# A change to a kernel

A Trainium2 kernel in raw Bass. Each change is traced through the code before it is run; then its result is given, and at the end why.

## The inputs

From the reference program:

~~~python
D_MODEL = 1024
BATCH = 1
SEQ = 1024
DEPTH = 1
DEC_BATCH = 8
DEC_SEQ = 1
PAST_LEN = 8192
PAGE_SIZE = 128
H_RET = 8
DK_RET = 64
DV_RET = 64
RET_WIDTH = H_RET * DV_RET
RET_CHUNK = 128
RET_ROPE_BASE = 10000.0
H_ATT = 8
HD_ATT = 64
ATT_WIDTH = H_ATT * HD_ATT
ATT_ROPE_THETA = 500000.0
ROT_DIMS = HD_ATT // 4
DILATIONS = ((128, 1), (512, 4), (2048, 16))
WINDOW_MAX = 2048
Q_BLOCK = 128
MIX_WIDTH = RET_WIDTH + ATT_WIDTH
PROJ_WIDTH = 4 * RET_WIDTH + 3 * ATT_WIDTH
PROJ_SPLITS = (RET_WIDTH, 2 * RET_WIDTH, 3 * RET_WIDTH, 4 * RET_WIDTH,
               4 * RET_WIDTH + ATT_WIDTH, 4 * RET_WIDTH + 2 * ATT_WIDTH)
D_FF = 2816
CONV_W = 3
PLE_DIM = 256
LN_EPS = 1e-5
ALPHA = (2 * DEPTH) ** 0.25
BETA = (8 * DEPTH) ** -0.25
kernel_name = "hymba_retnet_dilated_convffn_step"
_drawn_inputs = setup_inputs
def setup_inputs(seed: int = 0) -> dict:
    key = jax.random.key(seed)
    ks = jax.random.split(key, 22)
    f32 = jnp.float32
    win_buf = min(WINDOW_MAX, PAST_LEN)
    two_f = 2 * D_FF
    def nrm(k, shape, scale):
        return jax.random.normal(k, shape, f32) * scale
    return {
        'x_prompt': nrm(ks[0], (BATCH, SEQ, D_MODEL), 1.0),
        'x_sample': nrm(ks[1], (DEC_BATCH, DEC_SEQ, D_MODEL), 1.0),
        'cache_k_win': nrm(ks[2], (DEPTH, DEC_BATCH, win_buf, H_ATT, HD_ATT), 1.0),
        'cache_v_win': nrm(ks[3], (DEPTH, DEC_BATCH, win_buf, H_ATT, HD_ATT), 1.0),
        'state_ret': nrm(ks[4], (DEPTH, DEC_BATCH, H_RET, DK_RET, DV_RET), 0.5),
        'state_conv': nrm(ks[5], (DEPTH, DEC_BATCH, CONV_W - 1, two_f), 1.0),
        'p_prompt': nrm(ks[6], (DEPTH, BATCH, SEQ, PLE_DIM), 1.0),
        'p_sample': nrm(ks[7], (DEPTH, DEC_BATCH, DEC_SEQ, PLE_DIM), 1.0),
        'ln_in_g': 1.0 + nrm(ks[8], (D_MODEL,), 0.02),
        'ln_in_b': nrm(ks[9], (D_MODEL,), 0.02),
        'w_in': nrm(ks[10], (DEPTH, D_MODEL, PROJ_WIDTH), D_MODEL ** -0.5),
        'w_out': nrm(ks[11], (DEPTH, MIX_WIDTH, D_MODEL), BETA * MIX_WIDTH ** -0.5),
        'ln1_g': 1.0 + nrm(ks[12], (DEPTH, D_MODEL), 0.02),
        'ln1_b': nrm(ks[13], (DEPTH, D_MODEL), 0.02),
        'w_up': nrm(ks[14], (DEPTH, D_MODEL, two_f), D_MODEL ** -0.5),
        'conv_w': nrm(ks[15], (DEPTH, CONV_W, two_f), CONV_W ** -0.5),
        'conv_b': nrm(ks[16], (DEPTH, two_f), 0.02),
        'w_down': nrm(ks[17], (DEPTH, D_FF, D_MODEL), BETA * D_FF ** -0.5),
        'w_ple_gate': nrm(ks[18], (DEPTH, D_MODEL, D_MODEL), D_MODEL ** -0.5),
        'w_ple_proj': nrm(ks[19], (DEPTH, PLE_DIM, D_MODEL), BETA * PLE_DIM ** -0.5),
        'ln2_g': 1.0 + nrm(ks[20], (DEPTH, D_MODEL), 0.02),
        'ln2_b': nrm(ks[21], (DEPTH, D_MODEL), 0.02),
    }
def setup_inputs(seed=0):
    import zlib
    import numpy as np
    out = dict(_drawn_inputs(seed))
    spreads = {}
    factors = {'ln1_g': 2.824, 'ln1_b': 2.692, 'conv_b': 6.469, 'ln2_g': 2.943, 'ln2_b': 2.748}
    for name, (base, spread) in spreads.items():
        noise = np.random.default_rng([zlib.crc32(name.encode()), seed]).standard_normal(out[name].shape)
        drawn = base * np.exp(spread * noise) if base else spread * noise
        out[name] = __import__('jax').numpy.asarray(drawn.astype(out[name].dtype))
    for name, factor in factors.items():
        out[name] = (out[name] * factor).astype(out[name].dtype)
    return out
~~~

## The kernel

This version passes the check below. Parts that the changes do not touch are left out, as marked.

~~~python
from contextlib import ExitStack
import numpy as np
import concourse.bass as bass
from concourse import mybir
F32 = mybir.dt.float32
F16 = mybir.dt.float16
ALU = mybir.AluOpType
ACT = mybir.ActivationFunctionType
AX_X = mybir.AxisListType.X
ds = bass.ds
P = 128
D = 1024
SEQ = 1024
NB = 8
NT = SEQ // P
KD = D // P
H = 8
E = 64
# ... lines 19 to 23 left out
NCH = D_FF // P
# ... lines 25 to 29 left out
UNSCALE = 1.0 / (S_ACT * S_W)
ATT_SCALE = E ** -0.5
NEG = -1e30
BASE = 4
PASSES = ((0, 0), (0, 1), (1, 0))
Q_ORDER = [(h, q) for h in range(2) for q in (7, 3, 6, 2, 5, 1, 4, 0)]
# ... lines 36 to 42 stand in the diff
        stage = ["all"]
        def sb(stack, name, shape, dt=F32):
            return stack.enter_context(nc.sbuf_tensor(f"{stage[0]}_{name}", shape, dt))
        own, before = [], []
        def sems(names):
            made = [nc.alloc_semaphore(name=f"{stage[0]}_{n}") for n in names.split()]
            own.extend(made)
            return made
        def count_from_base(pool):
            for s in own:
                pool.sem_inc(s, BASE)
# ... lines 54 to 72 left out
        PS = outer.enter_context(nc.psum_tensor("PS", [P, 8, 512], F32))
        HRES = sb(outer, "HRES", [P, NT + 1, D])
        HT = sb(outer, "HT", [P, 2, KD, SEQ + NB], F16)
        M = (PS[:, 0:2], PS[:, 2:4])
# ... lines 77 to 83 left out
        WS = sb(outer, "WS", [P, 2, 2, KD, 512], F16)
# ... lines 85 to 96 left out
        with ExitStack() as st:
# ... lines 98 to 104 left out
            (const_in, stats_done, aggr_done, var_ready, rstd_ready, xn_ready, gained,
             h_ready, h_copied, turned, hi_ready, lo_ready, w_free, whi, tab_in) = sems(
                "const_in stats_done aggr_done var_ready rstd_ready xn_ready gained "
                    "h_ready h_copied turned hi_ready lo_ready w_free whi tab_in")
            stats_seen, = sems("stats_seen")
            CRAW = sb(st, "CRAW", [P, 4, P])
            SRAW = sb(st, "SRAW", [P, 2 * NB, P])
            par_in, par_turned = sems("par_in par_turned")
            x_in = sems("x_in0 x_in1 x_in2")
            w_in_s = sems("w_in_s0 w_in_s1")
            with nc.Block() as block:
                @block.sync
                def _(sp):
                    sp.sem_inc(w_free, 2)
# ... lines 119 to 129 left out
                    for j, v in ((0, ln_in_g), (1, ln_in_b)):
                        sp.dma_start(LNP[:, j], v.rearrange("(a n) -> a n", a=1).broadcast_to([P, D])).then_inc(const_in, 16)
                    sp.dma_start(IDENT[:], c_ident).then_inc(const_in, 16)
# ... lines 133 to 150 left out
                def _(dve):
                    nc.vector.memset(EPSC[:], -0.5).then_inc(stats_seen, 1)
                    def stats(t, u, n, sem, count):
                        dve.wait_ge(sem, BASE + count)
# ... lines 155 to 157 left out
                        dve.sem_inc(stats_seen, 1)
                        nc.vector.bn_aggr(MV[:n, u], BST[:n, u].rearrange("p a b -> p (a b)")).then_inc(aggr_done, 1)
                        dve.wait_ge(aggr_done, BASE + t + 1)
                        nc.vector.tensor_scalar(VE[:n, u:u + 1], MV[:n, u, 1:2], EPS, None, ALU.add).then_inc(var_ready, 1)
# ... lines 162 to 168 left out
                    def low(t, n, b):
                        dve.wait_ge(hi_ready, BASE + t + 1)
                        nc.vector.scalar_tensor_tensor(
                            HT[:, 1, :, ds(t * P, n)], PS[:, b:b + 2].rearrange("p b (k n) -> p (b k) n", k=4)[:, :, :n],
                            S_ACT, HT[:, 0, :, ds(t * P, n)], ALU.mult, ALU.subtract).then_inc(lo_ready, 1)
# ... lines 174 to 203 left out
                def _(pool):
# ... lines 205 to 210 left out
                    def shift(t, u, n):
# ... lines 212 to 214 left out
                        nc.gpsimd.tensor_tensor(HS[:n, u], XN[:n, u], LNP[:n, 1], ALU.add).then_inc(h_ready, 1)
# ... lines 216 to 226 left out
                def _(pe):
                    pe.wait_ge(const_in, BASE + 48)
                    def turn(t, u, n):
                        pe.wait_ge(h_ready, BASE + t + 1)
                        for k in range(KD):
                            last = nc.tensor.transpose(PS[:, 2 * u + k // 4, (k % 4) * P:(k % 4) * P + n],
                                                       HS[:n, u, k * P:(k + 1) * P], IDENT[:n, :n])
                        last.then_inc(turned, 1)
                    turn(0, 0, P)
                    turn(1, 1, P)
                    with pe.Fori(0, NT // 2 - 1) as i:
                        for u in range(2):
                            pe.wait_ge(lo_ready, BASE + 2 * i + u + 1)
                            turn(2 * i + u + 2, u, P)
                    pe.wait_ge(lo_ready, BASE + NT - 1)
# ... lines 242 to 278 left out
        with ExitStack() as st:
# ... lines 280 to 299 left out
            (z_ready, z_turned, v_ready, halves, rotated, qkt_ready, qg_ready, kg_ready, scored, sd_ready,
             out_ready, stats, stats_seen, aggr, var_ready, rstd_ready, state_ready, normed, r_ready, r_turned, rhi,
             rlo, pe_go, zs_out, w_free, whi, state_zero) = sems(
# ... lines 303 to 305 left out
            w_in_s = sems("w_in_s0 w_in_s1")
# ... lines 307 to 328 left out
            with nc.Block() as block:
                @block.sync
                def _(sp):
                    sp.sem_inc(w_free, 2)
                    def body(sp, p, last):
                        for c in range(4):
                            sp.wait_ge(w_free, BASE + 4 * p + c + 1)
                            for k in range(2):
                                if last:
                                    sp.dma_start(STG[:, c % 2, k, 0:384].rearrange("p (j n) -> p j n", j=3),
                                                 w_in_v[:, 2 * c + k, 4:7, 0, :]).then_inc(w_in_s[c % 2], 16)
                                else:
                                    sp.dma_start(STG[:, c % 2, k].rearrange("p (j n) -> p j n", j=4),
                                                 w_in_v[:, 2 * c + k, 0:4, p + 1, :]).then_inc(w_in_s[c % 2], 16)
                        sp.wait_ge(rotated, BASE + 18 * p + 18)
                        sp.wait_ge(v_ready, BASE + 9 * p + 9)
                        sp.dma_start(scratch[0:4, :, ds(p * P, P)].rearrange("j b n -> b j n"),
                                     ZS[:NB].rearrange("b (j n) -> b j n", j=4)).then_inc(zs_out, 16)
# ... lines 347 to 354 left out
                def _(pe):
                    def body(pe, p, kind):
                        slot = p % 2
                        for s in range(nsteps(kind)):
                            if kind != "after":
# ... lines 360 to 366 left out
                                if s == NT:
                                    pe.sem_inc(pe_go, 1)
# ... lines 369 to 411 left out
                def _(act):
                    def body(act, p, kind):
                        cols = 384 if kind == "last" else 512
                        for s in range(nsteps(kind)):
                            if kind != "after":
                                act.wait_ge(halves, BASE + 18 * p + 2 * s + 2)
                                if s < NT:
                                    if kind != "first":
                                        act.wait_ge(out_ready, BASE + 8 * (p - 1) + s + 1)
                                        act.wait_ge(r_ready, BASE + 8 * (p - 1) + s + 1)
                                    nc.scalar.activation(V[:, s], Z(s)[:, 256:384], ACT.Copy, scale=UNSCALE)
                                    nc.scalar.activation(G[:, s], Z(s)[:, 384:512], ACT.Silu, scale=UNSCALE).then_inc(v_ready, 1)
                                else:
                                    act.wait_ge(zs_out, BASE + 16 * p)
                                    nc.scalar.activation(ZS[:NB, 256:384], Z(s)[:NB, 256:384], ACT.Copy, scale=UNSCALE)
                                    nc.scalar.activation(ZS[:NB, 384:512], Z(s)[:NB, 384:512], ACT.Silu,
                                                         scale=UNSCALE).then_inc(v_ready, 1)
                            q, t = tile_at(s, 1, p, kind)
                            if t is not None:
                                act.wait_ge(z_turned, BASE + 8 * q + t + 1)
                                act.wait_ge(scored, BASE + 8 * q + t - 1)
                                act.wait_ge(qg_ready, BASE + 8 * q + t - 1)
                                nc.scalar.activation(QKT[:, t % 2], TB, ACT.Copy).then_inc(qkt_ready, 1)
                            q, t = tile_at(s, 4, p, kind)
                            if t is not None:
                                act.wait_ge(r_turned, BASE + 8 * q + t + 1)
                                nc.scalar.activation(MT[:, 0, q, t * P:(t + 1) * P], RB, ACT.Copy, scale=S_ACT).then_inc(rhi, 1)
                            if s in (1, 3, 5, 7) and kind != "after":
                                c = s // 2
                                act.wait_ge(w_in_s[c % 2], BASE + 64 * p + 32 * (c // 2) + 32)
                                if c == 0:
                                    act.wait_ge(z_ready, BASE + 9 * p)
                                nc.scalar.activation(WS[:, (p + 1) % 2, 0, 2 * c:2 * c + 2, 0:cols], STG[:, c % 2, :, 0:cols],
                                                     ACT.Copy, scale=S_W).then_inc(whi, 1)
                    staggered(body)(act)
                @block.vector
                def _(dve):
# ... lines 449 to 462 left out
                    def body(dve, p, kind):
# ... lines 464 to 533 left out
        with ExitStack() as st:
# ... lines 535 to 559 left out
            with nc.Block() as block:
                @block.sync
                def _(sp):
# ... lines 563 to 565 left out
                    def body(sp, p, last):
                        for c in range(0 if last else 4):
                            sp.wait_ge(w_free, BASE + 4 * p + c + 1)
                            for k in range(2):
                                sp.dma_start(STG[:, c % 2, k, 0:384].rearrange("p (j n) -> p j n", j=3),
                                             w_in_v[:, 2 * c + k, 4:7, p + 1, :]).then_inc(w_in_s[c % 2], 16)
                        for k in range(KD if last else 0):
                            sp.wait_ge(w_free, BASE + 4 * p + k + 1)
                            sp.dma_start(STG[:, k % 2], w_out[0, k * P:(k + 1) * P].rearrange("p (c n) -> p c n", c=2)).then_inc(w_in_s[k % 2], 16)
                        sp.wait_ge(rotated, BASE + 18 * p + 18)
                        for j, pr, sm in ((1, kwin_p, kwin_s), (2, vwin_p, vwin_s)):
                            cols = slice(j * P, (j + 1) * P)
                            sp.dma_start(pr.rearrange("a b (t p) h e -> p (a b t) (h e)", p=P)[:, :, ds(p * P, P)],
                                         QKV[:, 0:NT, cols]).then_inc(out_st, 16)
                            sp.dma_start(sm.rearrange("a b t h e -> (a b t) (h e)")[:, ds(p * P, P)],
                                         QKV[:NB, NT, cols]).then_inc(out_st, 16)
                        sp.dma_start(scratch[4:7, :, ds(p * P, P)].rearrange("j b n -> b j n"),
                                     QKV[:NB, NT].rearrange("b (j n) -> b j n", j=3)).then_inc(out_st, 16)
# ... lines 584 to 587 left out
                def _(pool):
                    count_from_base(pool)
                    def body(pool, p, last):
                        pool.wait_ge(o_ready, BASE + NQ * p)
                        pool.wait_ge(copied, BASE + 9 * p + 8)
                        pool.sem_inc(pool_go, 1)
                        nc.gpsimd.tensor_scalar(V16[:, 0], QKV[:, 0:NT, 256:384], 1.0, None, ALU.mult).then_inc(v_hi, 1)
                        pool.wait_ge(v_hi, BASE + p + 1)
                        nc.gpsimd.tensor_tensor(V16[:, 1], QKV[:, 0:NT, 256:384], V16[:, 0], ALU.subtract).then_inc(v_lo, 1)
                    steps(body)(pool)
                @block.tensor
                def _(pe):
# ... lines 600 to 636 left out
                    def body(pe, p, kind):
                        slot = p % 2
                        if kind != "after":
                            pe.wait_ge(masked, BASE + NQ * p)
                            pe.wait_ge(w_free, BASE + 4 * p + 2)
                        for s in range(NT + 2):
                            if s <= NT and kind != "after":
                                n = P if s < NT else NB
                                if s >= 2:
                                    pe.wait_ge(rotated, BASE + 18 * p + 2 * s - 2)
                                if s == NT:
                                    pe.sem_inc(pe_go, 1)
                                for k in range(KD):
                                    for a, b in PASSES:
                                        mm = nc.tensor.matmul(Z[:n, s % 2, 0:384], HT[:, a, k, s * P:s * P + n],
                                                              WS[:, slot, b, k, 0:384], start=(k == 0 and (a, b) == (0, 0)),
                                                              stop=(k == KD - 1 and (a, b) == (1, 0)))
                                mm.then_inc(z_ready, 1)
                            t = s - 1
                            if 0 <= t < NT and kind != "after":
                                pe.wait_ge(rotated, BASE + 18 * p + 2 * t + 2)
                                pe.wait_ge(qkt_low, BASE + 8 * p + t)
                                for j in range(2):
                                    mm = nc.tensor.transpose(TB[:, j * P:(j + 1) * P], QKV[:, t, j * P:(j + 1) * P], IDENT[:])
                                mm.then_inc(z_turned, 1)
                            if kind != "first" and s < 4:
                                attend(NQ + s, p - 1)
                            if kind != "first" and s == 5:
                                pe.wait_ge(att_ready, BASE + NQ * p)
                                for t in range(NT):
                                    mm = nc.tensor.transpose(MB[:, t // 4, (t % 4) * P:(t % 4 + 1) * P], ATT[:, t], IDENT[:])
                                mm.then_inc(att_turned, 1)
                        if kind != "after":
                            for n in range(NQ):
                                attend(n, p)
                    staggered(body)(pe)
                @block.scalar
                def _(act):
# ... lines 675 to 699 left out
                    def body(act, p, kind):
                        last = kind == "last"
                        if kind != "after":
                            act.wait_ge(out_st, BASE + 80 * p)
                            act.wait_ge(v_lo, BASE + p)
                            act.wait_ge(scored, BASE + NQ * p)
                        for s in range(NT + 2):
                            if kind != "first" and s < 2:
                                attend(NQ + s, p - 1, False)
                            if kind != "first" and s == 6:
                                act.wait_ge(att_turned, BASE + p)
                                nc.scalar.activation(MT[:, 0, HP + p - 1, :], MB.rearrange("p b n -> p (b n)"), ACT.Copy,
                                                     scale=S_ACT).then_inc(mhi, 1)
                            if kind == "after":
                                continue
                            if s <= NT:
                                n = P if s < NT else NB
                                act.wait_ge(halves, BASE + 18 * p + 2 * s + 2)
                                nc.scalar.activation(QKV[:n, s], Z[:n, s % 2, 0:384], ACT.Copy, scale=UNSCALE).then_inc(copied, 1)
                            t = s - 1
                            if 0 <= t < NT:
                                act.wait_ge(z_turned, BASE + 8 * p + t + 1)
                                nc.scalar.activation(QKT[:, 0, :, t * P:(t + 1) * P], TB.rearrange("p (j n) -> p j n", j=2),
                                                     ACT.Copy).then_inc(qkt_ready, 1)
                            if kind in ("first", "middle") and s in (1, 3, 5, 7):
                                c = s // 2
                                act.wait_ge(w_in_s[c % 2], BASE + 64 * p + 32 * (c // 2) + 32)
                                nc.scalar.activation(WS[:, (p + 1) % 2, 0, 2 * c:2 * c + 2, 0:384], STG[:, c % 2, :, 0:384],
                                                     ACT.Copy, scale=S_W).then_inc(whi, 1)
                            if last and s in (1, 3, 5, 7):
                                split_out(s // 2)
                        if kind != "after":
                            for n in range(NQ):
                                attend(n, p, last)
                    staggered(body)(act)
                @block.vector
                def _(dve):
# ... lines 737 to 774 left out
                    def body(dve, p, kind):
                        last = kind == "last"
# ... lines 777 to 820 left out
        with ExitStack() as st:
# ... lines 822 to 865 left out
            with nc.Block() as block:
# ... lines 867 to 903 left out
                def _(pool):
# ... lines 905 to 924 left out
                    nc.gpsimd.tensor_tensor(OUTER[:, 0], OUTER[:, 0], OUTER[:, 1], ALU.add).then_inc(half_sums, 1)
# ... lines 926 to 930 left out
                def _(dve):
# ... lines 932 to 963 left out
                    nc.vector.tensor_scalar(VE[:R8], MV[:R8, 1:2], EPS, None, ALU.add).then_inc(var_ready, 1)
# ... lines 965 to 973 left out
                    for twice in range(2):
                        nc.vector.scalar_tensor_tensor(MIX[:R8, 1, twice], ROW[:R8, 6], SR[:R8, PAT * P:], AO[:R8], ALU.mult,
                                                       ALU.add).then_inc(att_done, 1)
# ... lines 977 to 992 left out
                def _(pe):
# ... lines 994 to 1015 left out
                    pe.sem_inc(pv_done, 1)
# ... lines 1017 to 1025 left out
        with ExitStack() as st:
# ... lines 1027 to 1037 left out
            (ln_in, whi, wlo, mixed, r_ready, stats, stats_go, aggr, var_ready, rstd_ready, xn_ready, gained,
             h1_ready, h1_kept, turned, hi_ready, lo_ready, p_turned, phi, plo, gated, embedded, sig_ready,
             e_ready, row_ready, pe_go, up_in, up_hi) = sems(
# ... lines 1041 to 1043 left out
            w_in_s = sems("w_in_s0 w_in_s1")
            p_in = sems("p_in0 p_in1 p_in2")
# ... lines 1046 to 1049 left out
            with nc.Block() as block:
                @block.sync
                def _(sp):
                    for j, v in ((0, ln1_g), (1, ln1_b)):
                        sp.dma_start(LNP[:, j], v.broadcast_to([P, D])).then_inc(ln_in, 16)
# ... lines 1055 to 1071 left out
                def _(pe):
                    def mix(t, u, n):
                        pe.wait_ge(r_ready, BASE + t - 1)
                        pe.sem_inc(pe_go, 1)
                        mix_product(u, n, t * P).then_inc(mixed, 1)
                    def turn(t, n):
                        pe.wait_ge(h1_ready, BASE + t + 1)
                        pe.wait_ge(lo_ready, BASE + t)
# ... lines 1080 to 1083 left out
                    def turn_p(t, u, n, sem, count):
                        pe.wait_ge(sem, BASE + count)
# ... lines 1086 to 1089 left out
                    def embed(t, u, n, between=None):
                        pe.wait_ge(lo_ready, BASE + t + 1)
                        pe.wait_ge(sig_ready, BASE + t)
                        pe.sem_inc(pe_go, 1)
# ... lines 1094 to 1101 left out
                        pe.sem_inc(pe_go, 1)
# ... lines 1103 to 1106 left out
                    pe.sem_inc(mixed, 2)
# ... lines 1108 to 1170 left out
                def _(pool):
                    count_from_base(pool)
                    pool.wait_ge(ln_in, BASE + 32)
                    def shift(t, n):
# ... lines 1175 to 1179 left out
                        nc.gpsimd.tensor_tensor(H1[:n], R[:n], LNP[:n, 1], ALU.add).then_inc(h1_ready, 1)
# ... lines 1181 to 1184 left out
                def _(dve):
# ... lines 1186 to 1189 left out
                    def norm(t, u, n):
                        dve.wait_ge(mixed, BASE + t + 1)
                        dve.wait_ge(h1_ready, BASE + t)
                        nc.vector.scalar_tensor_tensor(R[:n], HRES[:n, t], ALPHA / UNSCALE, M[u][:n].rearrange("p b n -> p (b n)"),
                                                       ALU.mult, ALU.add).then_inc(r_ready, 1)
# ... lines 1195 to 1198 left out
                        dve.sem_inc(stats_go, 1)
                        nc.vector.bn_aggr(MV[:n], BST[:n].rearrange("p a b -> p (a b)")).then_inc(aggr, 1)
                        dve.wait_ge(aggr, BASE + t + 1)
                        nc.vector.tensor_scalar(VE[:n], MV[:n, 1:2], EPS / UNSCALE ** 2, None, ALU.add).then_inc(var_ready, 1)
# ... lines 1203 to 1205 left out
                        dve.wait_ge(ln_in, BASE + 32)
                        nc.vector.tensor_tensor(R[:n], R[:n], LNP[:n, 0], ALU.mult).then_inc(gained, 1)
                    def low(t, n):
                        dve.wait_ge(hi_ready, BASE + t + 1)
                        nc.vector.scalar_tensor_tensor(HT[:, 1, :, ds(t * P, n)], TB.rearrange("p b (k n) -> p (b k) n", k=4)[:, :, :n],
                                                       S_ACT, HT[:, 0, :, ds(t * P, n)], ALU.mult, ALU.subtract).then_inc(lo_ready, 1)
# ... lines 1212 to 1215 left out
                    def add(t, n):
# ... lines 1217 to 1221 left out
                        nc.vector.scalar_tensor_tensor(HRES[:n, t], HRES[:n, t], ALPHA, R[:n], ALU.mult, ALU.add).then_inc(e_ready, 1)
# ... lines 1223 to 1240 left out
                    with dve.Fori(0, NT // 2 - 1) as i:
                        for u in range(2):
                            low_p(2 * i + u + 1, 1 - u, P)
                            add(2 * i + u, P)
                    low_p(NT - 1, 1, P)
                    add(NT - 2, P)
                    low_p(NT, 0, NB)
                    low(NT, NB)
                    add(NT - 1, P)
                    add(NT, NB)
# ... lines 1251 to 1253 left out
        GROUP = 6
        FULL = NCH // GROUP
        S_G = 8.0
        UNDOWN = 1.0 / (S_G * S_W)
        T = SEQ + NB
        T3 = T // 3
        assert T == 3 * T3 and T3 <= 512 and NB + 2 <= T3
        with ExitStack() as st:
            SU = sb(st, "SU", [P, 2, KD, 2 * P])
            SD = sb(st, "SD", [P, 2, D])
            WD = (WS[:, 1].rearrange("p a (k c) n -> p (a k) (c n)", c=2)[:, 0:GROUP], sb(st, "WD", [P, GROUP, D], F16))
            HG = sb(st, "HG", [P, 2, GROUP, T], F16)
            C = sb(st, "C", [P, 2, T + 2])
            CB = sb(st, "CB", [P, 2, NB])
            PRD = sb(st, "PRD", [P, T])
            UC = sb(st, "UC", [P, 2 + NB, 2 * NCH])
# ... lines 1270 to 1285 stand in the diff
            DB = (PS[:, 6:8], PS[:, 4:6])
            def U(x):
                return PS[:, 3 * x:3 * x + 3, 0:T3]
            def C_from(x, first):
                return C[:, x, first:first + T].rearrange("p (b n) -> p b n", b=3)
            def groups(eng, body):
                with eng.Fori(0, FULL) as g:
                    body(g, GROUP, False)
                body(FULL, NCH - GROUP * FULL, True)
            def chunk_loop(eng, g, n, last, body):
                if last:
                    for l in range(n):
                        body(GROUP * g + l, l % 2, l, l == n - 1)
                else:
                    with eng.Fori(0, n // 2) as i:
                        for u in range(2):
                            body(GROUP * g + 2 * i + u, u, 2 * i + u, False)
            def ln_tiles(eng, first, second):
# ... lines 1304 to 1308 left out
                first(NT - 1, 1, P)
                second(NT - 2, 0, P)
                first(NT, 0, NB)
# ... lines 1312 to 1322 stand in the diff
                    sp.sem_inc(su_free, 3)
# ... lines 1324 to 1329 stand in the diff
                            sp.wait_ge(su_free, BASE + c + 2)
                            for x in range(2):
                                sp.dma_start(SU[:, 1 - u, :, x * P:(x + 1) * P],
# ... lines 1333 to 1335 left out
                    groups(sp, lambda g, n, last: chunk_loop(sp, g, n, last, load))
                    with sp.Fori(0, NT // 2) as i:
                        for u in range(2):
                            sp.wait_ge(y_ready, BASE + 2 * i + u + 1)
                            sp.dma_start(y_prompt[0, ds((2 * i + u) * P, P)], Y[:, u]).then_inc(y_st[u], 16)
                    sp.wait_ge(last_read, BASE + 1)
                    sp.dma_start(conv_p[0, 0].rearrange("r (c f) -> c r f", f=P), UO[:2 * NCH, 0:2]).then_inc(y_out, 16)
                    sp.dma_start(conv_s[0, :, 1].rearrange("b (c f) -> c b f", f=P), UO[:2 * NCH, 2:]).then_inc(y_out, 16)
                    sp.wait_ge(y_ready, BASE + NT + 1)
                    sp.dma_start(y_sample[:, 0], Y[:NB, 0]).then_inc(y_out, 16)
                    sp.wait_ge(y_out, BASE + 16 * 4)
# ... lines 1347 to 1350 left out
                def _(pe):
                    def up(c, u, l, final):
                        for x, ready in ((0, a_ready), (1, g_ready)):
# ... lines 1354 to 1357 left out
                            pe.sem_inc(pe_go, 1)
# ... lines 1359 to 1365 left out
                    def down(g, n, last):
                        def part(t, u, rows, chunks):
                            for l in chunks:
                                for half in range(2):
                                    for a, b in PASSES:
                                        mm = nc.tensor.matmul(DB[u][:rows, half], HG[:, a, l, ds(t * P, rows)],
                                                              WD[b][:, l, half * 512:(half + 1) * 512],
                                                              start=(l == 0 and (a, b) == (0, 0)), stop=(l == n - 1 and (a, b) == (1, 0)))
                            return mm
                        def tile(count, t, u, rows):
                            pe.wait_ge(added, BASE + count - 1)
                            pe.sem_inc(pe_go, 1)
                            part(t, u, rows, range(n)).then_inc(downed, 1)
                        pe.wait_ge(lo_ready, BASE + GROUP * g + n - 1)
                        pe.wait_ge(sd_free, BASE + GROUP * g + n + 1)
                        pe.sem_inc(pe_go, 1)
                        part(0, 0, P, range(n - 1))
                        pe.wait_ge(conved, BASE + 2 * (GROUP * g + n))
                        pe.wait_ge(s_conved, BASE + 2 * (GROUP * g + n))
                        pe.sem_inc(pe_go, 1)
                        part(1, 1, P, range(n - 1))
                        pe.wait_ge(lo_ready, BASE + GROUP * g + n)
                        pe.wait_ge(sd_free, BASE + GROUP * g + n + 2)
                        pe.sem_inc(pe_go, 1)
                        for t in range(2):
# ... lines 1391 to 1409 stand in the diff
                @block.scalar
                def _(act):
                    def up_high(c, u):
# ... lines 1413 to 1415 left out
                    def step(c, u, l, final, g):
                        if not final:
                            up_high(c + 1, 1 - u)
                        for x, ready in ((0, a_ready), (1, g_ready)):
# ... lines 1420 to 1422 left out
                            ch = ds(c + x * NCH, 1)
                            nc.scalar.activation(C_from(x, 0), U(x), ACT.Identity, scale=CWS[:, 2, ch], bias=CW[:, 3, ch])
                            nc.scalar.activation(CB[:, x], U(x)[:, 2, T3 - NB:], ACT.Identity, scale=CWS[:, 2, ch],
# ... lines 1426 to 1432 stand in the diff
                        nc.scalar.activation(C[:, 1, 0:SEQ], C[:, 1, 0:SEQ], ACT.Gelu_apprx_tanh)
                        nc.scalar.activation(CB[:, 1], CB[:, 1], ACT.Gelu_apprx_tanh).then_inc(gelu_done, 1)
                        act.wait_ge(prod_ready, BASE + c + 1)
                        nc.scalar.activation(HG[:, 0, l], PRD[:], ACT.Copy).then_inc(hi_ready, 1)
                    groups(act, lambda g, n, last: chunk_loop(act, g, n, last, lambda c, u, l, f: step(c, u, l, f, g)))
                    act.wait_ge(last_turned, BASE + 1)
# ... lines 1439 to 1441 left out
                    mm.then_inc(last_read, 1)
                @block.gpsimd
                def _(pool):
                    count_from_base(pool)
                    def low(c, u, l, final):
# ... lines 1447 to 1453 stand in the diff
                    def shift(t, u, n):
                        pool.wait_ge(gained, BASE + t + 1)
                        pool.wait_ge(y_st[u], BASE + 8 * (t - u))
                        nc.gpsimd.tensor_tensor(Y[:n, u], HRES[:n, t], LNP[:n, 1], ALU.add).then_inc(y_ready, 1)
                    ln_tiles(pool, scale, shift)
                @block.vector
                def _(dve):
# ... lines 1461 to 1465 left out
                    def step(c, u, l, final):
                        if not final:
                            up_low(c + 1, 1 - u)
                        for x in range(2):
# ... lines 1470 to 1472 left out
                            nc.vector.scalar_tensor_tensor(C_from(x, 1), U(x), CWS[:, 1, ch], C_from(x, 1), ALU.mult, ALU.add).then_inc(tap1, 1)
                            nc.vector.scalar_tensor_tensor(CB[:, x].unsqueeze(2), ST[:, 1::2, ch], CW[:, 1, ch], CB[:, x].unsqueeze(2),
                                                           ALU.mult, ALU.add).then_inc(s_tap1, 1)
                            dve.wait_ge(tap1, BASE + 2 * c + x + 1)
                            nc.vector.scalar_tensor_tensor(C_from(x, 2), U(x), CWS[:, 0, ch], C_from(x, 2), ALU.mult, ALU.add).then_inc(conved, 1)
                            dve.wait_ge(s_tap1, BASE + 2 * c + x + 1)
                            nc.vector.scalar_tensor_tensor(CB[:, x].unsqueeze(2), ST[:, 0::2, ch], CW[:, 0, ch], CB[:, x].unsqueeze(2),
                                                           ALU.mult, ALU.add).then_inc(s_conved, 1)
                            if x == 0:
                                dve.wait_ge(dhi, BASE + c + 1)
                                nc.vector.scalar_tensor_tensor(WD[1][:, l, :], SD[:, u], S_W, WD[0][:, l, :], ALU.mult,
                                                               ALU.subtract).then_inc(sd_free, 1)
                        dve.wait_ge(gelu_done, BASE + c + 1)
                        dve.wait_ge(lo_ready, BASE + c)
                        nc.vector.scalar_tensor_tensor(PRD[:, SEQ:], CB[:, 0], S_G, CB[:, 1], ALU.mult, ALU.mult)
                        nc.vector.scalar_tensor_tensor(PRD[:, 0:SEQ], C[:, 0, 0:SEQ], S_G, C[:, 1, 0:SEQ], ALU.mult,
                                                       ALU.mult).then_inc(prod_ready, 1)
                    def add(count, t, u, n):
# ... lines 1491 to 1499 stand in the diff
                        dve.sem_inc(stats_go, 1)
                        for c in range(2):
                            nc.vector.bn_stats(BST[:n, u, c], HRES[:n, t, c * 512:(c + 1) * 512]).then_inc(stats, 1)
                        dve.wait_ge(stats, BASE + 2 * t + 2)
                        dve.sem_inc(stats_go, 1)
                        nc.vector.bn_aggr(MV[:n, u], BST[:n, u].rearrange("p a b -> p (a b)")).then_inc(aggr, 1)
                        dve.wait_ge(aggr, BASE + t + 1)
                        nc.vector.tensor_scalar(VE[:n, u:u + 1], MV[:n, u, 1:2], EPS, None, ALU.add).then_inc(var_ready, 1)
                    def norm(t, u, n):
                        dve.wait_ge(rstd_ready, BASE + t + 1)
                        nc.vector.tensor_scalar(HRES[:n, t], HRES[:n, t], MV[:n, u, 0:1], RSTD[:n, u:u + 1], ALU.subtract,
                                                ALU.mult).then_inc(xn_ready, 1)
                        dve.wait_ge(xn_ready, BASE + t + 1)
                        nc.vector.tensor_tensor(HRES[:n, t], HRES[:n, t], LNP[:n, 0], ALU.mult).then_inc(gained, 1)
                    def group(g, n, last):
                        chunk_loop(dve, g, n, last, step)
                        if last:
# ... lines 1517 to 1523 stand in the diff
def constants():
    f = np.float32
    def angles(pos, n_rot, base):
        half = n_rot // 2
        inv = (base ** (-np.arange(half, dtype=f) / f(half)).astype(np.float64)).astype(f)
        ang = (pos.astype(f)[:, None] * inv[None, :]).astype(np.float64)
        return np.stack([np.cos(ang), np.sin(ang)], 1)
    pos = np.concatenate([np.arange(SEQ), np.full(P, PAST)])
    rope_ret = (angles(pos, E, 10000.0) * UNSCALE).reshape(NT + 1, P, 2, E // 2).transpose(1, 0, 2, 3)
    rope_att = (angles(pos, E // 4, 500000.0) * UNSCALE).reshape(NT + 1, P, 2, E // 8).transpose(1, 0, 2, 3)
    lg = np.log(1.0 - 2.0 ** (-5.0 - np.arange(H)))
    i = np.arange(P)
    rel = i[None, :] - i[:, None]
    decay = np.where(rel[:, None, :] >= 0, np.exp(lg[None, :, None] * np.maximum(rel, 0)[:, None, :]), 0.0) * E ** -0.5
    head = 2 * np.arange(HP)[None, :] + (np.arange(P) // E)[:, None]
    gq = np.exp(lg[head][:, :, None] * (i + 1.0)[None, None, :])
    kdec = np.repeat(np.exp(lg[None, :] * (P - 1.0 - i[:, None])) * E ** -0.5, E, axis=1)
    gchunk = np.exp(lg[head] * P)
    dist = i[:, None] + (SEQ - P) - np.arange(SEQ)[None, :]
    count = sum(((dist >= 0) & (dist <= w) & (dist % d == 0)).astype(int) for w, d in ((128, 1), (512, 4), (2048, 16)))
# ... lines 1544 to 1555 stand in the diff
    import concourse.bacc as bacc
    from concourse.bass_utils import run_bass_kernel_spmd
    nc = bacc.Bacc("TRN2", target_bir_lowering=False, num_devices=1)
    arrays, args = {}, []
    for name in _INS:
        arrays[f"in_{name}"] = np.ascontiguousarray(inputs[name])
    for name, table in zip(_CONSTS, constants()):
# ... lines 1563 to 1570 left out
~~~

## The check

Each version is built for the chip and then run in the instruction-level simulator with its race detector on. The run must end, and the outputs must be finite and agree with the reference within bounds. A version can fail by a data race, a semaphore race, a deadlock, NaN or inf, wrong values, a read of memory that it has not written, or a refusal by the build. The simulator fills memory that was never written with NaN and refuses most reads of bytes that still belong to an earlier tile.

## Change 1, to the kernel above

~~~diff
--- before.py
+++ after.py
@@ -36,7 +36,7 @@
 def build(nc, x_prompt, x_sample, cache_k, cache_v, state_ret, state_conv, p_prompt, p_sample,
           ln_in_g, ln_in_b, w_in, w_out, ln1_g, ln1_b, w_up, conv_w, conv_b, w_down,
           w_ple_gate, w_ple_proj, ln2_g, ln2_b,
-          c_ident, c_rope_ret, c_rope_att, c_decay, c_gq, c_kdec, c_gchunk, c_mask, c_gsample, c_own,
+          c_ident, c_rope_ret, c_rope_att, c_decay, c_gq, c_kdec, c_gchunk, c_mask, c_gsample, c_own, c_sum,
           y_prompt, y_sample, kwin_p, vwin_p, ret_p, conv_p, kwin_s, vwin_s, ret_s, conv_s, debug=None):
     outer = ExitStack()
     with outer:
@@ -1270,16 +1270,18 @@
             UO = sb(st, "UO", [P, 2 + NB, P])
             LNP = sb(st, "LNP", [P, 2, D])
             Y = sb(st, "Y", [P, 2, D])
+            ACC = sb(st, "ACC", [P, D])
+            SUMS = sb(st, "SUMS", [P, NB])
             BST = sb(st, "BST", [P, 2, 2, 6])
             MV = sb(st, "MV", [P, 2, 2])
             VE = sb(st, "VE", [P, 2])
             RSTD = sb(st, "RSTD", [P, 2])
             (ln_in, su_free, sd_free, uhi, dhi, a_ready, g_ready, first_tap, tap1, conved, kept, s_tap1, s_conved, gelu_done, prod_ready,
              hi_ready, lo_ready, downed, added, stats, stats_go, aggr, var_ready, rstd_ready, xn_ready, gained,
-             y_ready, y_out, last_turned, last_read, pe_go, c_zero) = sems(
+             y_ready, y_out, last_turned, last_read, pe_go, c_zero, parts_done, acc_ready, s_summed) = sems(
                 "ln_in su_free sd_free uhi dhi a_ready g_ready first_tap tap1 conved kept s_tap1 s_conved gelu_done prod_ready "
                     "hi_ready lo_ready downed added stats stats_go aggr var_ready rstd_ready xn_ready gained "
-                    "y_ready y_out last_turned last_read pe_go c_zero")
+                    "y_ready y_out last_turned last_read pe_go c_zero parts_done acc_ready s_summed")
             u_in = sems("u_in0 u_in1")
             d_in = sems("d_in0 d_in1")
             y_st = sems("y_st0 y_st1")
@@ -1312,11 +1314,10 @@
                 second(NT - 1, 1, P)
                 second(NT, 0, NB)
             def tile_loop(eng, g, body):
-                base = (NT + 1) * g
+                base = NT * g
                 with eng.Fori(0, NT // 2) as i:
                     for u in range(2):
                         body(base + 2 * i + u, 2 * i + u, u, P)
-                body(base + NT, NT, 0, NB)
             with nc.Block() as block:
                 @block.sync
                 def _(sp):
@@ -1324,6 +1325,7 @@
                     sp.sem_inc(sd_free, 2)
                     for j, v in ((0, ln2_g), (1, ln2_b)):
                         sp.dma_start(LNP[:, j], v.broadcast_to([P, D])).then_inc(ln_in, 16)
+                    sp.dma_start(SUMS[:], c_sum).then_inc(ln_in, 16)
                     sp.dma_start(conv_s[0, :, 0], state_conv[0, :, 1]).then_inc(y_out, 16)
                     def load(c, u, l, final):
                         if not final:
@@ -1391,19 +1393,34 @@
                             part(t, t, P, [n - 1]).then_inc(downed, 1)
                         with pe.Fori(1, NT // 2) as i:
                             for u in range(2):
-                                tile((NT + 1) * g + 2 * i + u, 2 * i + u, u, P)
+                                tile(NT * g + 2 * i + u, 2 * i + u, u, P)
                         if last:
                             pe.wait_ge(kept, BASE + 2 * NCH)
                             pe.wait_ge(conved, BASE + 2 * NCH)
                             for r in range(2 + NB):
                                 mm = nc.tensor.transpose(PS[:2 * NCH, r // 4, (r % 4) * P:(r % 4 + 1) * P], UC[:, r], IDENT[:])
                             mm.then_inc(last_turned, 1)
-                        tile((NT + 1) * g + NT, NT, 0, NB)
+                        pe.wait_ge(added, BASE + NT * g + NT - 1)
+                        pe.sem_inc(pe_go, 1)
+                        for half in range(2):
+                            for r in range(n // 2):
+                                for j in range(4):
+                                    l = 2 * r + j // 2
+                                    mm = nc.tensor.matmul(DB[0][32 * j:32 * j + 2 * NB, half], HG[:, :, l, SEQ:T],
+                                                          WD[j % 2][:, l, half * 512:(half + 1) * 512],
+                                                          start=(r == 0), stop=(r == n // 2 - 1))
+                        mm.then_inc(parts_done, 1)
+                        if last:
+                            pe.wait_ge(ln_in, BASE + 48)
+                            pe.wait_ge(acc_ready, BASE + FULL + 2)
+                            for half in range(2):
+                                mm = nc.tensor.matmul(DB[0][:NB, half], SUMS[:], ACC[:, half * 512:(half + 1) * 512], start=True, stop=True)
+                            mm.then_inc(s_summed, 1)
                     def group(g, n, last):
-                        pe.wait_ge(added, BASE + (NT + 1) * g - 1)
+                        pe.wait_ge(added, BASE + NT * g)
                         pe.sem_inc(pe_go, 1)
                         chunk_loop(pe, g, n, last, up)
-                        pe.wait_ge(added, BASE + (NT + 1) * g)
+                        pe.wait_ge(acc_ready, BASE + g + 1)
                         pe.sem_inc(pe_go, 1)
                         down(g, n, last)
                     groups(pe, group)
@@ -1426,7 +1443,7 @@
                                                  bias=CW[:, 3, ch]).then_inc(first_tap, 1)
                             if x == 0:
                                 act.wait_ge(d_in[u], BASE + 8 * (c - u) + 16)
-                                act.wait_ge(downed, BASE + (NT + 1) * g)
+                                act.wait_ge(parts_done, BASE + g)
                                 nc.scalar.activation(WD[0][:, l], SD[:, u], ACT.Copy, scale=S_W).then_inc(dhi, 1)
                         act.wait_ge(conved, BASE + 2 * c + 2)
                         act.wait_ge(s_conved, BASE + 2 * c + 2)
@@ -1447,7 +1464,7 @@
                         pool.wait_ge(hi_ready, BASE + c + 1)
                         nc.gpsimd.tensor_tensor(HG[:, 1, l, :], PRD[:], HG[:, 0, l, :], ALU.subtract).then_inc(lo_ready, 1)
                     groups(pool, lambda g, n, last: chunk_loop(pool, g, n, last, low))
-                    pool.wait_ge(ln_in, BASE + 32)
+                    pool.wait_ge(ln_in, BASE + 48)
                     def scale(t, u, n):
                         pool.wait_ge(var_ready, BASE + t + 1)
                         nc.gpsimd.tensor_tensor(RSTD[:n, u:u + 1], VE[:n, u:u + 1], EPSC[:n, 0:1], ALU.pow).then_inc(rstd_ready, 1)
@@ -1491,9 +1508,17 @@
                         dve.wait_ge(downed, BASE + count + 1)
                         nc.vector.scalar_tensor_tensor(HRES[:n, t], DB[u][:n].rearrange("p b n -> p (b n)"), UNDOWN, HRES[:n, t],
                                                        ALU.mult, ALU.add).then_inc(added, 1)
+                    def add_parts(g):
+                        dve.wait_ge(parts_done, BASE + g + 1)
+                        dve.wait_ge(acc_ready, BASE + g + 1)
+                        nc.vector.tensor_tensor(ACC[:], DB[0].rearrange("p b n -> p (b n)"), ACC[:], ALU.add).then_inc(acc_ready, 1)
                     def stats_of(t, u, n):
-                        count = (NT + 1) * FULL + t
-                        dve.wait_ge(downed, BASE + count + 1)
+                        count = NT * FULL + t
+                        if n == P:
+                            dve.wait_ge(downed, BASE + count + 1)
+                        else:
+                            add_parts(FULL)
+                            dve.wait_ge(s_summed, BASE + 1)
                         nc.vector.scalar_tensor_tensor(HRES[:n, t], DB[u][:n].rearrange("p b n -> p (b n)"), UNDOWN, HRES[:n, t],
                                                        ALU.mult, ALU.add).then_inc(added, 1)
                         dve.wait_ge(added, BASE + count + 1)
@@ -1517,7 +1542,9 @@
                             ln_tiles(dve, stats_of, norm)
                         else:
                             tile_loop(dve, g, add)
-                    dve.wait_ge(ln_in, BASE + 32)
+                            add_parts(g)
+                    dve.wait_ge(ln_in, BASE + 48)
+                    nc.vector.memset(ACC[:], 0.0).then_inc(acc_ready, 1)
                     nc.vector.memset(C[:, :, T:], 0.0).then_inc(c_zero, 1)
                     dve.wait_ge(c_zero, BASE + 1)
                     groups(dve, group)
@@ -1544,12 +1571,13 @@
     mask = np.where(count > 0, np.log(np.maximum(count, 1)) / ATT_SCALE, NEG)
     gsample = np.tile(np.exp(lg), NB)[:, None]
     own_head = np.tile(np.eye(H), (NB, 1))
+    part_sum = np.tile(np.concatenate([np.eye(NB), np.eye(NB), np.zeros((2 * NB, NB))]), (4, 1))
     return [np.ascontiguousarray(a, dtype=f) for a in
-            (np.eye(P), rope_ret, rope_att, decay, gq, kdec, gchunk, mask, gsample, own_head)]
+            (np.eye(P), rope_ret, rope_att, decay, gq, kdec, gchunk, mask, gsample, own_head, part_sum)]
 _INS = ['x_prompt', 'x_sample', 'cache_k_win', 'cache_v_win', 'state_ret', 'state_conv', 'p_prompt', 'p_sample',
         'ln_in_g', 'ln_in_b', 'w_in', 'w_out', 'ln1_g', 'ln1_b', 'w_up', 'conv_w', 'conv_b', 'w_down',
         'w_ple_gate', 'w_ple_proj', 'ln2_g', 'ln2_b']
-_CONSTS = ['ident', 'rope_ret', 'rope_att', 'decay', 'gq', 'kdec', 'gchunk', 'mask', 'gsample', 'own_head']
+_CONSTS = ['ident', 'rope_ret', 'rope_att', 'decay', 'gq', 'kdec', 'gchunk', 'mask', 'gsample', 'own_head', 'part_sum']
 _OUTS = [(1, SEQ, D), (NB, 1, D), (1, 1, SEQ, H, E), (1, 1, SEQ, H, E), (1, 1, H, E, E), (1, 1, 2, 2 * D_FF),
          (1, NB, 1, H, E), (1, NB, 1, H, E), (1, NB, H, E, E), (1, NB, 2, 2 * D_FF)]
 def kernel(**inputs):
~~~

### Trace

1. Hunks in order.
 - `build` gains `c_sum`.
 - The last stage gains `ACC` [128,1024] and `SUMS` [128,8] fp32, with semaphores `parts_done`, `acc_ready` and `s_summed`.
 - `tile_loop` drops the 8-row tile; its base becomes `NT * g`.
 - The sync queue loads `SUMS`, incrementing `ln_in`.
 - PE `down`: the sample tile becomes column-tiled products into `DB[0]` (banks 6-7), plus a final product of `SUMS` and `ACC`. The `added` counts are renumbered.
 - Scalar: the wait before the `WD[0]` write becomes `parts_done`.
 - Pool and vector: `ln_in` waits become 48.
 - Vector: `add_parts`, a new branch in `stats_of`, a memset of `ACC`.
 - Constants: `part_sum`, appended to the list and to `_CONSTS`.

2. Names. The old name list ends `pe_go c_zero` on both sides; the tuple and the string each append the same three in the same order. `c_sum` follows `c_own`, and `part_sum` follows `own_head` in both lists. Its shape: 8+8+16 = 32 rows, tiled four times, gives [128,8], which matches `SUMS`. The argument assembly is left out.

3. Space. Printed or derivable bytes per partition: HRES 36864, HT 33024, WS 32768, SU 16384, SD 8192, WD 12288, HG 24768, C 8272, CB 64, PRD 4128, UC 1760, UO 5120, LNP 8192, Y 8192, ACC 4096, SUMS 32. These add to 204144. The statistics tiles add 128, giving 204272. `ST`, `CW`, `CWS` and `IDENT` are declared in left-out lines; from their indexing they come to about 2816 + 704 + 528 + 512, giving 208832. The Trainium skill's SBUF page gives about 208 KiB usable, 212992 bytes. About 4160 bytes remain for unseen outer tiles. It fits on what is printed, but the total cannot be closed.

4. Operands of the new products. `HG[:, :, l, SEQ:T]` is [128, 2, 8], so 16 stationary columns with K = 128. The outer step is 6·1032 = 6192 elements, well within 16 bits. `WD[j % 2][:, l, ...]` is 512 fp16 columns, and the output `DB[0][32*j:32*j+16, half]` is one bank wide at partitions 0, 32, 64 and 96. The skill's TensorE page allows those column starts, with the column taken from the output's start. Does each `start` destroy another group? The PSUM page makes a first matmul clear the bits of one bank in the quadrants it writes. The four groups lie in four quadrants and the two halves in two banks, so no group clears another's bits. All use one row tile, so the two-row-tile collision does not arise.

5. Arithmetic. With n = 6, r = 0..2 and l = 2r + j//2 covers 0..5; with n = 4, r = 0..1 covers 0..3. j = 0 and 2 use the high weights, j = 1 and 3 the low. Rows 0-7 of each quadrant hold the high activations, rows 8-15 the low. Summing all of them through `part_sum` gives (hi+lo)(hi+lo), one more term than `PASSES` had, and a tiny one. `UNDOWN` is still applied once, in `stats_of`.

6. `add_parts` reads all 128 rows of `DB[0]`, but only 16 of each 32 are written by the new products. What do the others hold? Tile t = 6 has u = 0 and writes 128 rows by 1024 columns into `DB[0]` in the same group, including the last. A first matmul clears bits, not data. So rows 16-31 are old finite sums, gathered into `ACC` and then multiplied by exact zeros of `part_sum`. Finite times zero is zero, so neither NaN nor unwritten memory enters.

7. `added`. Groups 0, 1, 2 add 8 each. `tile(NT*g+2i+u, ...)` waits `count - 1`: for g = 1, t = 2 it waits for 9, which is tile 0's add; for t = 7, 14, which is tile 5's. The new products wait `NT*g + NT - 1`: for g = 0 that is 7, tile 6's add, the last reader of `DB[0]`. `group` waits `NT*g`, tile 7's add, before `up` overwrites banks 4-5, which are `DB[1]`. In the last group, `stats_of` waits 24+t+1; after t = 8 the count is 33 = `count + 1`. These agree.

8. `acc_ready`. The memset gives BASE+1. `add_parts(0)` waits BASE+1 and leaves 2; `add_parts(2)` leaves 4; `add_parts(3)` leaves 5 = `FULL + 2`, which PE awaits before overwriting `DB[0][:NB]`. Before `down` in group g PE waits g+1: for g = 0 the memset, for g = 1 `add_parts(0)`, so `DB[0]` is free for `part(0, 0)`. All increments above BASE come from one engine, each chained by a wait on the earlier one, so no other increment can meet a wait.

9. Can `up` of group g+1 collide with `add_parts(g)`? `U` covers banks 0-5, `add_parts` reads banks 6-7. The last-group transposes use banks 0-2 (r//4 for r up to 9). No shared bank.

10. `WD` and `HG` reuse. Scalar in group g waits `parts_done >= BASE + g`; PE increments it on its last product of group g-1, and the TensorE page says matmuls complete in order, so earlier reads of `WD` and `HG` are over too. The vector write of `WD[1]` waits `dhi`, which follows. Scalar's `HG[:, 0, l]` write comes later in the same step, and Pool's waits `hi_ready`. Closed. Was the old wait also protecting an add? Only a count of PE work, `downed`, was awaited; nothing is lost.

11. Cycles. Vector in group g runs tiles 0-7, then `add_parts(g)`, needing `parts_done` g+1; PE needs only tile 6's add for that. In the last group `ln_tiles` issues `stats_of(7)` before `stats_of(8)`, and PE's wait for 24+7 is met by tile 6. In `stats_of(8)` the vector engine runs `add_parts(3)` first, then waits `s_summed`, which PE gives after `acc_ready` 5. No circle.

12. `downed`. The sample tile no longer increments it. `add` waits `count + 1` with the base `NT*g`; the first two parts and six tiles give 8 per group. Consistent.

13. `ln_in`. Three DMAs give 48, and the printed waits in this stage all moved to 48. Vector waits 48 before the memset; each of these waits asks for the full 48, so no wait meets a partial count. PE waits for `SUMS` itself. `SUMS[:]` and `ACC` are fp32, so this is an fp32 product, for which `pe_go` is not used elsewhere either (transposes of `UC` come straight after two waits); the fp32 matmul loads its own weights. The fp16 products do have `pe_go` after their wait.

14. Vector legality: `add_parts` has one PSUM input and one SBUF input, both from partition 0, with an in-place output of equal shape. `DB[0]` rearranges to 1024 contiguous columns. The memset and first add are ordered by `acc_ready`.

15. Weighing. No fault follows from the printed lines. The riskiest access is `add_parts` reading rows the new products leave alone; tile 6's full-height write and the zero rows of `part_sum` close it. Remaining doubt is space in left-out allocations and the builder's acceptance of an output at partition 96. The forecast is a pass.

Verdict before the run: it passes the check (chance of passing: 77 in 100).

### Result

The version was refused by the build.

~~~text
AssertionError: matmul: the stationary operand (lhsT) lowers to [[12384, 128], [6192, 2], [1, 8]], which must be a [K, M] pattern with exactly one free dimension (got 3 dims including the partition dim); slice or rearrange lhsT so its free dims merge (the compiler back end: "RHS AP can only have one free dimension")
  line 1426, in _: groups(pe, group)
  line 1295, in groups: body(g, GROUP, False)
  line 1425, in group: down(g, n, last)
  line 1409, in down: mm = nc.tensor.matmul(DB[0][32 * j:32 * j + 2 * NB, half], HG[:, :, l, SEQ:T],
~~~

## Trying a fix

The build refuses the stationary operand `HG[:, :, l, SEQ:T]`. `HG` is [P, 2, GROUP, T] with T = 1032, so a partition row is 2·6·1032 = 12384 elements, the high and low planes lie 6·1032 = 6192 apart, and eight sample columns have step 1. Those are the message's three pairs. Steps 6192 and 1 cannot merge into one free dim. The change's matmul line set this off; step 4 checked only the step's size. A repair needs one plane per product. An output cannot start at row 8 of a quadrant, so both planes accumulate into rows 0-7. Rows 8-15 then keep tile 6's sums, so `part_sum` must hold zeros there. A packed copy would need more space and ordering. `SUMS[:]`, the other new stationary operand, has one free dim.

~~~diff
--- before.py
+++ after.py
@@ -1407,7 +1407,8 @@
                                 for j in range(4):
                                     l = 2 * r + j // 2
-                                    mm = nc.tensor.matmul(DB[0][32 * j:32 * j + 2 * NB, half], HG[:, :, l, SEQ:T],
-                                                          WD[j % 2][:, l, half * 512:(half + 1) * 512],
-                                                          start=(r == 0), stop=(r == n // 2 - 1))
+                                    for a in range(2):
+                                        mm = nc.tensor.matmul(DB[0][32 * j:32 * j + NB, half], HG[:, a, l, SEQ:T],
+                                                              WD[j % 2][:, l, half * 512:(half + 1) * 512],
+                                                              start=(r == 0 and a == 0), stop=(r == n // 2 - 1 and a == 1))
                         mm.then_inc(parts_done, 1)
                         if last:
@@ -1572,5 +1573,5 @@
     gsample = np.tile(np.exp(lg), NB)[:, None]
     own_head = np.tile(np.eye(H), (NB, 1))
-    part_sum = np.tile(np.concatenate([np.eye(NB), np.eye(NB), np.zeros((2 * NB, NB))]), (4, 1))
+    part_sum = np.tile(np.concatenate([np.eye(NB), np.zeros((3 * NB, NB))]), (4, 1))
     return [np.ascontiguousarray(a, dtype=f) for a in
             (np.eye(P), rope_ret, rope_att, decay, gq, kdec, gchunk, mask, gsample, own_head, part_sum)]
~~~

Each product now has one free dim of eight columns. Only the first of each quadrant's group in a bank starts it, so the planes add, and the new matrix counts each partial row once and ignores old ones. No semaphore count or tile size changes. The refusal came before later code was built, so the output at partition 96 and the final fp32 product remain untested. Their counts agree on paper, so passing is likelier than not. Chance of passing: 77 in 100.

The patched version passed the check.

The run confirms the patched version in the simulator; it was not run on a chip. The patch cures the refused operand and keeps the column tiles, `ACC` and `part_sum`. The try's sentence that a repair needs one plane per product is too strict: a layout in which the two planes' sample columns lie 8 elements apart would also merge into one free dim. The patch gives up the packing of sixteen columns: a group of six now issues 48 sample products, where the change had 24 and the starting kernel 36. The pass covers the changed `part_sum` only together with the new loop, as no run tested either hunk alone.

## Why change 1 failed

The deciding rule comes from the message: a stationary operand is a `[K, M]` pattern with exactly one free dimension. Two axes count as one only where the outer step equals the inner step times the inner count, here 8.

Before the change, the projection products took `HT[:, a, k, s * P:s * P + n]` and the down products `HG[:, a, l, ds(t * P, rows)]`. Each index `a` picks one plane, so each of these operands has one free dim.

On a chip. The build refuses this version, so no program exists and nothing reaches a chip.

The trace in hindsight. Step 4 went wrong. It found the sixteen columns and the outer step, then asked only whether that step fits 16 bits, and so assumed that a stationary operand may have two free dims. The printed kernel gave a hint, not the rule: its projection and down products each fix the high/low index.

Step 3's sum recounts to 204272 bytes with the statistics tiles. Its verdict on space holds, since the patched version builds with the same tiles. Step 6's argument also holds there, with rows 8-31 of each quadrant in place of 16-31. The counts of steps 7, 8 and 12 hold as well.

To carry over. When a change gives a matmul a stationary operand that spans two tensor axes, write out its step and count pairs and check that the free dims merge into one; a step that fits its field is not enough.
